# A change to a kernel

A Trainium2 kernel in Tile for eight cores. Each change is traced through the code before it is run; then its result is given, and at the end why.

## The inputs

From the reference program:

~~~python
D_MODEL = 1024
BATCH = 1
SEQ = 1024
DEPTH = 2
GRID_W = 64
CTX_LEN = 256
HEAD_DIM = 64
Q_BLOCK = 128
WINDOW = 128
ROPE_THETA = 10000.0
EPS = 1e-6
NEG_INF = -1e30
A_Q_HEADS = 8
A_KV_HEADS = 2
A_GROUP = A_Q_HEADS // A_KV_HEADS
B_HEADS = 8
B_Q_RANK = 256
B_KV_RANK = 128
B_NOPE = 64
B_ROPE = 32
B_V = 64
C_Q_HEADS = 8
C_KV_HEADS = 2
C_GROUP = C_Q_HEADS // C_KV_HEADS
D_HEADS = 4
D_V = 2 * HEAD_DIM
EVEN_SIZES = (A_Q_HEADS * HEAD_DIM, A_KV_HEADS * HEAD_DIM, A_KV_HEADS * HEAD_DIM, B_Q_RANK, B_KV_RANK, B_ROPE)
ODD_SIZES = (C_Q_HEADS * HEAD_DIM, C_KV_HEADS * HEAD_DIM, C_KV_HEADS * HEAD_DIM,
             D_HEADS * 2 * HEAD_DIM, D_HEADS * 2 * HEAD_DIM, D_HEADS * D_V)
EVEN_IN = sum(EVEN_SIZES)
ODD_IN = sum(ODD_SIZES)
MIX_WIDTH = A_Q_HEADS * HEAD_DIM + B_HEADS * B_V
FFN_HIDDEN = -(-8 * D_MODEL // (3 * 256)) * 256
N_EVEN = (DEPTH + 1) // 2
N_ODD = DEPTH // 2
kernel_name = "hybrid_diffusion_prefix_trunk"
_drawn_inputs = setup_float32
def setup_float32(seed: int = 0) -> dict:
    key = jax.random.key(0)
    ks = jax.random.split(key, 24)
    D = D_MODEL
    def nrm(k, shape, scale):
        return jax.random.normal(k, shape, jnp.float32) * scale
    return {
        "x": nrm(ks[0], (BATCH, SEQ, D), 1.0),
        "c": nrm(ks[1], (BATCH, D), 1.0),
        "ctx": nrm(ks[2], (BATCH, CTX_LEN, D), 1.0),
        "c_ctx": nrm(ks[3], (D,), 1.0),
        "ada_w": nrm(ks[4], (DEPTH, D, 6 * D), 0.5 * D ** -0.5),
        "ada_b": nrm(ks[5], (DEPTH, 6 * D), 0.02),
        "norm_g": 1.0 + nrm(ks[6], (DEPTH, 4, D), 0.1),
        "ffn_w_in": nrm(ks[7], (DEPTH, D, 2 * FFN_HIDDEN), D ** -0.5),
        "ffn_w_out": nrm(ks[8], (DEPTH, FFN_HIDDEN, D), FFN_HIDDEN ** -0.5),
        "ev_w_in": nrm(ks[9], (N_EVEN, D, EVEN_IN), D ** -0.5),
        "ev_sink": nrm(ks[10], (N_EVEN, A_Q_HEADS), 0.5),
        "ev_q_norm": 1.0 + nrm(ks[11], (N_EVEN, B_Q_RANK), 0.1),
        "ev_w_uq": nrm(ks[12], (N_EVEN, B_Q_RANK, B_HEADS * (B_NOPE + B_ROPE)), B_Q_RANK ** -0.5),
        "ev_kv_norm": 1.0 + nrm(ks[13], (N_EVEN, B_KV_RANK), 0.1),
        "ev_w_ukv": nrm(ks[14], (N_EVEN, B_KV_RANK, B_HEADS * (B_NOPE + B_V)), B_KV_RANK ** -0.5),
        "ev_w_out": nrm(ks[15], (N_EVEN, MIX_WIDTH, D), MIX_WIDTH ** -0.5),
        "od_w_in": nrm(ks[16], (N_ODD, D, ODD_IN), D ** -0.5),
        "od_qk_norm": 1.0 + nrm(ks[17], (N_ODD, 2, HEAD_DIM), 0.1),
        "od_lambda": nrm(ks[18], (N_ODD, 4, HEAD_DIM), 0.1),
        "od_subln": 1.0 + nrm(ks[19], (N_ODD, D_V), 0.1),
        "od_w_out": nrm(ks[20], (N_ODD, MIX_WIDTH, D), MIX_WIDTH ** -0.5),
    }
def setup_float32(seed=0):
    import zlib
    import numpy as np
    out = dict(_drawn_inputs(seed))
    spreads = {}
    factors = {'ev_sink': 8.0, 'ev_q_norm': 6.746, 'od_qk_norm': 8.0, 'od_subln': 4.178}
    for name, (base, spread) in spreads.items():
        noise = np.random.default_rng([zlib.crc32(name.encode()), seed]).standard_normal(out[name].shape)
        drawn = base * np.exp(spread * noise) if base else spread * noise
        out[name] = __import__('jax').numpy.asarray(drawn.astype(out[name].dtype))
    for name, factor in factors.items():
        out[name] = (out[name] * factor).astype(out[name].dtype)
    return out
def setup_inputs():
    return {k: jnp.asarray(v).astype(jnp.bfloat16) for k, v in setup_float32(0).items()}
~~~

## The kernel

This version passes the check below. Parts that the changes do not touch are left out, as marked.

~~~python
import math
from contextlib import ExitStack
import ml_dtypes
import numpy as np
import concourse.bass as bass
from concourse import mybir
BF = mybir.dt.bfloat16
F32 = mybir.dt.float32
AF = mybir.ActivationFunctionType
ALU = mybir.AluOpType
AX = mybir.AxisListType
bf16 = ml_dtypes.bfloat16
NC = 8
TX, TCX = 128, 32
T = TX + TCX
EPS = 1e-6
NEG = -1e30
GROUPS = [list(range(8))]
LAM_INIT = 0.8 - 0.6 * math.exp(-0.3)
NHID = 22
TAPS = None
def input_shard_spec():
    ax = ("core_a", "core_b", "hbm")
    return {"x": (None, ax, None), "ctx": (None, ax, None), "ada_w": (None, None, ax)}
def _const_table():
    t = np.zeros((128, 800), np.float32)
    t[:, 0:128] = np.eye(128)
    t[:, 128:256] = 1.0
    for b in range(2):
        t[b * 64:(b + 1) * 64, 256 + b * 64:256 + (b + 1) * 64] = 1.0
    t[0, 384:512] = 1.0
    t[64, 384:512] = 1.0
    for b in range(4):
        for i in range(16):
            t[b * 32 + i + 16, 512 + b * 32 + i] = -1.0
            t[b * 32 + i, 512 + b * 32 + i + 16] = 1.0
    for b in range(2):
        for i in range(8):
# ... lines 39 to 43 left out
TAB_F = 128 * 4 + 640 + 256
# ... lines 45 to 71 left out
def kernel(tc, ins, outs):
    nc = tc.nc
    es = ExitStack()
    with es:
        cst = es.enter_context(tc.sbuf_pool(name="cst", bufs=1))
        ap_ = es.enter_context(tc.sbuf_pool(name="act", bufs=1))
        wp = es.enter_context(tc.sbuf_pool(name="wp", bufs=8))
        tp = es.enter_context(tc.sbuf_pool(name="tp", bufs=2))
        pp = es.enter_context(tc.psum_pool(name="pp", bufs=2))
        _build(nc, tc, ins, outs[0], cst, ap_, wp, tp, pp)
def _build(nc, tc, ins, out, cst, act, wp, tp, pp):
    pe, dve, sc, gp = nc.tensor, nc.vector, nc.scalar, nc.gpsimd
    def tap(name, ap):
        if TAPS is None:
            return
        d = nc.dram_tensor("tap_" + name, list(ap.shape), ap.dtype, kind="Internal")
        gp.dma_start(out=d[:], in_=ap)
        TAPS.append(name)
    def mm(o, l, r, start, stop):
        return pe.matmul(o, lhsT=l, rhs=r, start=start, stop=stop)
    rr = [0]
    def small(shape, dt=F32):
        rr[0] ^= 1
        return pp.tile(shape, dt, name="psm", tag="ST" if rr[0] else "O", bufs=3 if rr[0] else 2)
    sc.preload_act_table_set("natural_log_exp_and_others")
    pid = nc.partition_id()
    VA = cst.tile([112, 128], BF, name="VA")
    CT = cst.tile([128, 800], BF, name="CT")
    ctab = nc.inline_tensor(_const_table(), "ctab")
    xin = tp.tile([128, 1024], BF, name="xin", tag="xin", bufs=1)
    cin = tp.tile([32, 1024], BF, name="cin", tag="PT", bufs=2)
    VB = cst.tile([70, 128], BF, name="VB")
    TAB = cst.tile([128, TAB_F], BF, name="TAB")
    tabd = nc.inline_tensor(_core_table(), "tabd")
    SK = cst.tile([1, 8], BF, name="SK")
    SKC = cst.tile([4, 2], BF, name="SKC")
    LMB = cst.tile([1, 4, 64], BF, name="LMB")
    sy = nc.sync
    sy.dma_start(out=VA[0:8, :], in_=ins["c"][0].rearrange("(k f) -> k f", f=128))
    sc.dma_start(out=VA[8:16, :], in_=ins["c_ctx"][:].rearrange("(k f) -> k f", f=128))
    sc.dma_start(out=VA[16:112, :], in_=ins["ada_b"][:].rearrange("l (k f) -> (l k) f", f=128))
    sy.dma_start(out=CT[:], in_=ctab[:])
    sc.dma_start(out=xin[:], in_=ins["x"][0])
    sy.dma_start(out=cin[:], in_=ins["ctx"][0])
    sc.dma_start(out=VB[0:64, :], in_=ins["norm_g"][:].rearrange("l i (k f) -> (l i k) f", f=128))
    sc.dma_start(out=VB[64:66, :], in_=ins["ev_q_norm"][0].rearrange("(k f) -> k f", f=128))
    sc.dma_start(out=VB[66:67, :], in_=ins["ev_kv_norm"][0:1, :])
    sc.dma_start(out=VB[67:68, :], in_=ins["od_subln"][0:1, :])
    sc.dma_start(out=VB[68:70, 0:64], in_=ins["od_qk_norm"][0])
    sc.dma_start(out=VB[68:70, 64:128], in_=ins["od_qk_norm"][0])
# ... lines 122 to 132 left out
    WSZ = 4352
    def wtile():
        return wp.tile([128, WSZ], BF, name="w", tag="w")
    def wview(t, off, *dims):
        n = int(np.prod(dims))
        v = t[:, off:off + n]
        if len(dims) == 2:
            return v.rearrange("p (a b) -> p a b", a=dims[0])
        if len(dims) == 3:
            return v.rearrange("p (a b c) -> p a b c", a=dims[0], b=dims[1])
        return v
    hold = [None]
    def wload(dst, src):
        d = nc.sync.dma_start(out=dst, in_=src)
        if hold[0] is not None:
            tc.add_manual_dep(d.ins, hold[0].ins.name,
                              mybir.DependencyInfo(mybir.DependencyClass.Sync, mybir.DependencyReason.DATA), reason="hold")
    def load_ada(l):
        r = []
        for hf in range(2):
            t = wtile()
            v = wview(t, 0, 8, 384)
            wload(v, ins["ada_w"][l].rearrange("(k p) n -> p k n", p=128)[:, :, hf * 384:(hf + 1) * 384])
            r.append(v)
        return r
    def load_cols(w, col_ranges, rows=1024, off=0, t=None):
        t = t if t is not None else wtile()
        k = rows // 128
        n = sum(b - a for a, b in col_ranges)
        v = wview(t, off, k, n)
        o = 0
        for a, b in col_ranges:
            wload(v[:, :, o:o + b - a], w.rearrange("(k p) n -> p k n", p=128)[:, :, a:b])
            o += b - a
        return t, v
    def load_q(w):
        t = wtile()
        raw = wview(t, 0, 8, 512)
        wload(raw, w.rearrange("(k p) n -> p k n", p=128)[:, :, 0:512])
        return raw
    def proj_q(raw, h, n, j):
        p = small([128, n])
        for k in range(8):
            for g in range(2):
                mm(p[g * 64:(g + 1) * 64, :], raw[:, k, g * 256 + j * 64:g * 256 + (j + 1) * 64], h[:, k, 0:n], k == 0, k == 7)
        return p
    def load_wout(w, perm2):
        r = []
        for hf in range(2):
            t = wtile()
            v = wview(t, 0, 8, 512)
            cs = slice(hf * 512, (hf + 1) * 512)
            for b in range(2):
                if b == 1 and not perm2:
                    wload(v[:, 4:8, :], w[512:1024, cs].rearrange("(k p) n -> p k n", p=128))
                else:
                    for g in range(2):
                        r0 = b * 512 + g * 256
                        wload(v[g * 64:(g + 1) * 64, b * 4:b * 4 + 4, :],
                              w[r0:r0 + 256, cs].rearrange("(j d) n -> d j n", d=64))
            r.append(v)
        return r
    def load_ffn(l):
        w1, w2 = [], []
        def l1(c):
            t = wtile()
            v = wview(t, 0, 8, 2, 256)
            src = ins["ffn_w_in"][l].rearrange("(k p) n -> p k n", p=128)
            for s in range(2):
                wload(v[:, :, s, :], src[:, :, s * 2816 + c * 256:s * 2816 + (c + 1) * 256])
            w1.append(v)
        def l2(c, t=None):
            t = t if t is not None else wtile()
            n = min(4, NHID - c * 4)
            v = wview(t, 0, n, 1024)
            wload(v, ins["ffn_w_out"][l][c * 512:c * 512 + n * 128, :].rearrange("(k p) n -> p k n", p=128))
            w2.append(v)
        for c in range(11):
            if c == 6:
                big = act.tile([128, 10240], BF, name="w2a", tag="GK")
                for i in range(2):
                    l2(i, big[:, i * 4096:(i + 1) * 4096])
                l2(5, act.tile([128, 2576], BF, name="w2e", tag="GC"))
            l1(c)
        for c in range(2, 5):
            l2(c)
        return w1, w2[:2] + w2[3:] + w2[2:3]
    ADA = [load_ada(0)]
    sc.dma_start(out=SK[:], in_=ins["ev_sink"][0:1, :])
    sc.dma_start(out=SKC[:], in_=ins["ev_sink"][0].rearrange("(g h) -> h g", h=4))
    sc.dma_start(out=LMB[:], in_=ins["od_lambda"][0:1, :, :])
    wei = ins["ev_w_in"][0]
    ta, WA = load_cols(wei, [(512, 768), (1024, 1184)])
    KB = act.tile([128, 8, 8 * T], BF, name="KB", tag="GK")
# ... lines 227 to 229 left out
    NGW = cst.tile([128, 4, 128], BF, name="NGW")
    gp.memset(NGW[:], 0.0)
    NGB = cst.tile([128, 8, 128], BF, name="NGB")
    gp.memset(NGB[:], 0.0)
    NGD = cst.tile([128, 4, 128], BF, name="NGD")
    gp.memset(NGD[:], 0.0)
    NGC = cst.tile([128, 4, 128], BF, name="NGC")
# ... lines 237 to 239 left out
    VAT = cst.tile([128, 112], F32, name="VAT")
    dve.tensor_copy(VAT[:], vps[:])
    e1 = tp.tile([128, 16], F32, name="e1", tag="e1", bufs=1)
# ... lines 243 to 245 left out
    SC = cst.tile([128, 2, 8], BF, name="SC")
# ... lines 247 to 250 left out
    VBT = cst.tile([128, 70], F32, name="VBT")
    sc.activation(VBT[:], vps2[:], AF.Copy)
    MOD = []
    def mods(l):
# ... lines 255 to 260 left out
        mine = tp.tile([128, 12], F32, name="mm_", tag=f"modm{l}", bufs=1)
        mi = dve.tensor_copy(mine[:], ps[:])
        ev = cst.tile([128, 8, 12], F32, name=f"modg{l}")
        with tc.collective(replica_groups=GROUPS, shared_outs=[ev[:]], sems=1, stream=f"m{l}") as cc:
            (recv,) = cc.sems
            cc.remote_dma_broadcast_einops(ev[:], mine[:], remote_sem=recv, repeat="R p f -> S p R f")
            cc.wait_inc(recv, 16, acquire=[ev[:]])
        m = cst.tile([128, 2, 48], F32, name=f"mod{l}")
        d = {"mine": mine}
        MOD.append(d)
        def part(a, b, names):
            d["done"] = dve.tensor_tensor(m[:, :, a:b].rearrange("p s (r b) -> p s r b", b=6),
# ... lines 273 to 275 left out
            for nm, i, ci, kind in names:
                o = cst.tile([128, 2, 8], F32, name=f"{nm}_{l}")
# ... lines 278 to 288 left out
        def rest():
            part(18, 48, [("G1", 1, 2, 0), ("A2", 2, 4, 1), ("G2", 3, 5, 0)])
        d["rest"] = rest
    XT = act.tile([128, 8, T], F32, name="XT")
    xb = act.tile([128, 8, T], BF, name="xb")
    SSX = act.tile([128, T], F32, name="SSX")
    for hf in range(2):
        px = pp.tile([128, 4, T], BF, name="px", tag="S", bufs=3)
# ... lines 297 to 306 left out
    hold[0] = MOD[0]["done"]
    tabi = gp.dma_start(out=TAB[:], in_=tabd[bass.ds(pid, 1), :, :].rearrange("o p f -> (o p) f"))
    _, WUKV = load_cols(ins["ev_w_ukv"][0], [(0, 1024)], rows=128, off=3328, t=ta)
    WUKV = WUKV[:, 0, :]
    WQA = load_q(wei)
    tcq, WCQ = load_cols(wei, [(768, 1024)])
    _, WUQ = load_cols(ins["ev_w_uq"][0], [(0, 768)], rows=256, off=2048, t=tcq)
    hold[0] = None
    rxi = [None]
    def order(a, b):
        tc.add_manual_dep(a.ins, b.ins.name,
                          mybir.DependencyInfo(mybir.DependencyClass.NoSync, mybir.DependencyReason.DATA), reason="act table")
    def rstd_of(ss, n, d, P=128, dt=BF):
        ln = tp.tile([P, n], F32, name="ln", tag="ln")
        sc.activation(ln[:], ss, AF.Ln, scale=1.0 / d, bias=EPS)
        r = tp.tile([P, n], dt, name="rs", tag="rs")
        rxi[0] = sc.activation(r[:], ln[:], AF.Exp, scale=-0.5)
        return r
    def bc(ap, k):
        return ap.unsqueeze(1).to_broadcast([ap.shape[0], k, ap.shape[1]])
    GX = act.tile([128, 8, T], BF, name="GX")
    lastp = [None]
    def expand_gate(G):
        e_ = gp.tensor_copy(GX[:, :, 0:TX], G[:, 0, :].unsqueeze(2).to_broadcast([128, 8, TX]))
        order(e_, lastp[0])
        gp.tensor_copy(GX[:, :, TX:T], G[:, 1, :].unsqueeze(2).to_broadcast([128, 8, TCX]))
    def modulate(xn, r, A, B, n):
        h = act.tile([128, 8, T], BF, name="hT", tag="hT", bufs=2)
        t = tp.tile([128, 8, T], BF, name="nt", tag="nt", bufs=1)
# ... lines 336 to 348 left out
    def warm(n, after=None, lhs=None):
        bk = pp.tile([128, 512], F32, name="warm", tag="O")
        for i in range(n):
            w = mm(bk[:], lhs if lhs is not None else ident, CT[:, 0:512], True, True)
            if after is not None:
                order(w, after)
    def norm_first(A, B):
        sq = tp.tile([128, 8, T], BF, name="sq", tag="sq", bufs=1)
        sc.activation(sq[:, 0:4, :], xb[:, 0:4, :], AF.Square)
        dve.tensor_tensor(sq[:, 4:8, :], xb[:, 4:8, :], xb[:, 4:8, :], ALU.mult)
        ss = small([128, T])
        for k in range(8):
            mm(ss[:], ones, sq[:, k, :], k == 0, k == 7)
        r = rstd_of(ss[:], T, 1024)
        dve.tensor_copy(SSX[:], ss[:])
        return modulate(xb[:], r, A, B, T)
    def resid_norm(pm, G, n, A, B, to_ffn):
        yg = act.tile([128, 8, T], BF, name="yg", tag="yg")
        st = pp.tile([128, 3, n], F32, name="st3", tag="ST", bufs=3)
        for m in range(8):
            p = pm(m)
            w3 = tp.tile([128, 3, n], BF, name="w3", tag="w3", bufs=3)
# ... lines 371 to 381 left out
        a = tp.tile([128, n], F32, name="sa", tag="sa", bufs=1)
# ... lines 383 to 388 left out
        u = tp.tile([128, 8, T], BF, name="sq", tag="sq", bufs=1)
        xn = tp.tile([128, 8, T], BF, name="xn", tag="xin", bufs=1)
# ... lines 391 to 405 left out
    def out_proj(w, mixT, G, n, A, B):
        def pm(m):
            p = small([128, n])
            for k in range(8):
                mm(p[:], w[m // 4][:, k, (m % 4) * 128:(m % 4) * 128 + 128], mixT[:, k, 0:n], k == 0, k == 7)
            return p[:]
        return resid_norm(pm, G, n, A, B, True)
    def ffn(w1, w2, h, n, tail, mid):
        hh = act.tile([128, NHID, T], BF, name="hh", tag="hh")
        last = None
        for j in range(NHID):
# ... lines 417 to 426 left out
            sg = tp.tile([128, n], F32, name="sg", tag="sg", bufs=3)
            last = sc.activation(sg[:], pg[:], AF.Silu)
            dve.tensor_tensor(hh[:, j, 0:n], sg[:], pu[:], ALU.mult)
        pl = sc.preload_act_table_set("natural_log_exp_and_others")
        tc.add_manual_dep(pl.ins, last.ins.name,
                          mybir.DependencyInfo(mybir.DependencyClass.NoSync, mybir.DependencyReason.DATA), reason="act table")
        return tail(w2, hh)
    def ffn_out(G, n, A, B):
        def run(w2, hh):
            per = 3
            banks = [pp.tile([128, per, n], F32, name="f2", tag="S", bufs=3) for _ in range(3)]
            KO = 16
            def f2(m, k):
                mm(banks[m // per][:, m % per, :], w2[k // 4][:, k % 4, m * 128:(m + 1) * 128], hh[:, k, 0:n],
                   k == 0 and m % per == 0, k == NHID - 1 and (m == 7 or m % per == per - 1))
            for k in range(KO):
                for m in range(8):
                    f2(m, k)
            def pm(m):
                if m % per == 0:
                    for mm_ in range(m, min(m + per, 8)):
                        for k in range(KO, NHID):
                            f2(mm_, k)
                return banks[m // per][:, m % per, :]
            return resid_norm(pm, G, n, A, B, False)
        return run
    FQ = 4
    FM = 128 // FQ
    FS = [slice(f * FM, (f + 1) * FM) for f in range(FQ)]
    streams = [0]
    prb = cst.tile([1, 4], BF, name="prb")
    def probe(src, i):
        return gp.tensor_copy(prb[0:1, i:i + 1], src)
    def gather(dst, src):
        streams[0] += 1
        with tc.collective(replica_groups=GROUPS, shared_outs=[dst], sems=1, stream=f"g{streams[0]}") as cc:
            (recv,) = cc.sems
            cc.remote_dma_broadcast_einops(dst, src, remote_sem=recv, repeat="R p f -> S p R f")
            cc.wait_inc(recv, 16, acquire=[dst])
    def final_prep(G):
        xlo = tp.tile([128, 8, TX], BF, name="xlo", tag="sq", bufs=1)
        gp.tensor_tensor(xlo[:], XT[:, :, 0:TX], xb[:, :, 0:TX], ALU.subtract)
        xrow = act.tile([128, FQ, 1024 // FQ], F32, name="xrow", tag="KBc")
        grow = act.tile([128, 1024 // FQ], F32, name="grow", tag="GV")
        comb = tp.tile([128, FQ, FM], F32, name="comb", tag="comb", bufs=1)
        for f in FS:
            gp.tensor_copy(comb[f], ident[f, f].unsqueeze(1).to_broadcast([FM, FQ, FM]))
        kq = 8 // FQ
        for a in range(FQ):
            if a * kq % 4 == 0:
                px = small([128, 512])
            for i in range(kq):
                o = (a * kq + i) % 4 * 128
                for src, st in ((xb, True), (xlo, False)):
                    for f in range(FQ):
                        mm(px[FS[f], o:o + 128], src[:, f * kq + i, a * FM:(a + 1) * FM], ident, st, not st)
            if (a + 1) * kq % 4 == 0:
                w = 4 // kq
                dve.tensor_copy(xrow[:, a + 1 - w:a + 1, :], px[:].rearrange("p (a n) -> p a n", a=w))
        pg = small([128, kq * 128])
        for k in range(8):
            dg = tp.tile([128, 128], BF, name="dg", tag="dg")
            dve.tensor_scalar(dg[:], ident, G[:, 0, k:k + 1], None, ALU.mult)
            mm(pg[FS[k // kq], (k % kq) * 128:(k % kq) * 128 + 128], ones[:, 0:FM], dg[:], True, True)
        sc.activation(grow[:], pg[:], AF.Copy)
        return xrow, grow, comb
    def ffn_final(xrow, grow, comb):
        def run(w2, hh):
            n = 1024 // FQ
            for a in range(FQ):
                b = pp.tile([128, n], F32, name="f2", tag="S", bufs=3)
                for k in range(NHID):
                    for f in range(FQ):
                        mm(b[FS[f], :], hh[:, k, a * FM:(a + 1) * FM], w2[k // 4][:, k % 4, f * n:(f + 1) * n],
                           k == 0, k == NHID - 1)
                jq = tp.tile([128, 512], BF, name="junk", tag="junk", bufs=1)
                ssq = tp.tile([128, 1], F32, name="ssq2", tag="ssq2")
                sc.activation(jq[:, 0:n], b[:], AF.Square, accum_out=ssq[:])
                ps = small([128, 1])
                mm(ps[:], comb[:].rearrange("p a b -> p (a b)"), ssq[:], True, True)
                r = rstd_of(ps[:], 1, 1024, dt=F32)
                t = tp.tile([128, n], F32, name="ft", tag="PT", bufs=2)
                dve.scalar_tensor_tensor(t[:], b[:], r[:], grow[:], ALU.mult, ALU.mult)
                ro = tp.tile([128, n], BF, name="ro", tag="ro")
                dve.tensor_tensor(ro[:], t[:], xrow[:, a, :], ALU.add)
                gt = wtile()
                GO = wview(gt, 0, 8, n)
                gather(GO, ro[:])
                for f in range(FQ):
                    eng = nc.sync if f % 2 == 0 else sc
                    eng.dma_start(out=out[0, :, f * n:(f + 1) * n].rearrange("(r a p) c -> a p r c", r=8, a=FQ)[a],
                                  in_=GO[FS[f]])
        return run
    def proj(wcols, h, M, n, nk=8):
        p = small([M, n])
        for k in range(nk):
            mm(p[:], wcols(k), h[:, k, 0:n], k == 0, k == nk - 1)
        return p
    def rope(raw, nt, cos, sin, pr, dst, P0=0, P=128):
        for i0 in range(0, nt, 4):
            n = min(4, nt - i0)
            rp = pp.tile([128, n, TX], F32, name="rp", tag="S", bufs=3)
            mm(rp[P0:P0 + P], pr, raw[:, i0:i0 + n, 0:TX], True, True)
            t1 = tp.tile([128, 4, TX], BF, name="t1", tag="t1")
            t2 = tp.tile([128, 4, TX], BF, name="t2", tag="t2")
            v1, v2 = t1[P0:P0 + P, 0:n, :], t2[P0:P0 + P, 0:n, :]
            dve.tensor_tensor(v1, raw[:, i0:i0 + n, 0:TX], bc(cos, n), ALU.mult)
            dve.tensor_tensor(v2, rp[P0:P0 + P], bc(sin, n), ALU.mult)
            dve.tensor_tensor(dst[:, i0:i0 + n, 0:TX], v1, v2, ALU.add)
# ... lines 536 to 540 left out
    kraw = tp.tile([128, 1, T], BF, name="kraw", tag="kraw", bufs=1)
    sc.activation(kraw[:, 0, :], p[:], AF.Copy)
    SA = act.tile([128, 320], BF, name="SA")
    p = proj(lambda k: WA[:, k, 128:256], h, 128, T)
    vaT = tp.tile([128, T], BF, name="vaT", tag="vaT", bufs=1)
# ... lines 546 to 552 left out
    GA = act.tile([128, 8, 322], BF, name="GA", tag="GC")
    gather(GA[:, :, 0:320], SA[:])
    p = proj(lambda k: WA[:, k, 256:384], h, 128, T)
    sqk = tp.tile([128, T], BF, name="sqk", tag="sqk")
# ... lines 557 to 560 left out
    ckv = act.tile([128, T], BF, name="ckv")
    dve.scalar_tensor_tensor(ckv[:], p[:], VBT[:, 66:67], r[:], ALU.mult, ALU.mult)
    pk = pp.tile([128, T], F32, name="pk", tag="S", bufs=3)
    for k in range(8):
        mm(pk[64:96, :], WA[:, k, 384:416], h[:, k, :], k == 0, k == 7)
    per = tp.tile([128, 1, T], BF, name="per", tag="per", bufs=1)
    sc.activation(per[64:96, 0, :], pk[64:96, :], AF.Copy)
    rope(per[64:96], 1, cosB, sinB, permB, per[64:96], 64, 32)
    KBs = act.tile([97, 8, T], BF, name="KBs", tag="qbig")
# ... lines 570 to 579 left out
    VBs = act.tile([128, 8 * 65 + 32], BF, name="VBs")
# ... lines 581 to 585 left out
    dve.tensor_copy(VBs[:, 520:552], ckv[:, TX:T])
    gather(KB[0:97], KBs[:].rearrange("p h t -> p (h t)"))
    VG = act.tile([128, 8, 552], BF, name="VG", tag="GV")
    gather(VG[:], VBs[:])
    qA = act.tile([128, 4, T], BF, name="qA", tag="qA")
    qraw = tp.tile([128, 4, T], BF, name="qraw", tag="qraw", bufs=1)
# ... lines 592 to 595 left out
    qAc = act.tile([128, 128], BF, name="qAc")
    dve.tensor_copy(qAc[:].rearrange("p (j q) -> p j q", j=4), qraw[:, :, TX:T])
    SKF = cst.tile([128, 8], F32, name="SKF")
# ... lines 599 to 601 left out
    NSK8 = cst.tile([128, 8], F32, name="NSK8")
    dve.tensor_scalar(NSK8[:], SKF[:], -8.0, None, ALU.mult)
    SKCF = cst.tile([128, 2], F32, name="SKCF")
# ... lines 605 to 607 left out
    NSKC8 = cst.tile([128, 2], F32, name="NSKC8")
    dve.tensor_scalar(NSKC8[:], SKCF[:], -8.0, None, ALU.mult)
    prev = (pid + 7) % 8
    nxt = (pid + 1) % 8
    KW = act.tile([128, 2, 128], BF, name="KW")
    VAg = act.tile([128, 5, 2, 65], BF, name="VAg")
    gp.memset(VAg[:, :, :, 64:65], 1.0)
    for i, sl in enumerate((prev, nxt)):
        dve.tensor_copy(KW[:, i, :], GA[:, bass.ds(sl, 1), 0:128].rearrange("p o f -> p (o f)"))
        dve.tensor_copy(VAg[:, i, :, 0:64],
                        GA[:, bass.ds(sl, 1), 128:256].rearrange("p o (g d) -> p (o g) d", g=2))
    dve.tensor_copy(VAg[:, 4, :, 0:64], SA[:, 128:256].rearrange("p (g d) -> p g d", g=2))
    KAc = act.tile([128, 256], BF, name="KAc")
    dve.tensor_copy(KAc[:].rearrange("p (r t) -> p r t", r=8), GA[:, :, 256:288])
    VAc = act.tile([128, 256], BF, name="VAc")
# ... lines 623 to 627 left out
    cq = act.tile([128, 2, T], BF, name="cq")
    qB = act.tile([128, 8, T], BF, name="qB", tag="qB2")
    dve.memset(qB[96:128], 0.0)
    def fill_cq(i):
        def run():
            p = proj(lambda k: WCQ[:, k, i * 128:(i + 1) * 128], h, 128, T)
            if i == 0:
                fill_cq.sq = tp.tile([128, 2, T], BF, name="sqq", tag="sqq", bufs=1)
            sc.activation(fill_cq.sq[:, i, :], p[:], AF.Square)
            dve.tensor_scalar(cq[:, i, :], p[:], VBT[:, 64 + i:65 + i], None, ALU.mult)
        return run
    def fill_cqn():
        ss = small([128, T])
        for i in range(2):
            mm(ss[:], ones, fill_cq.sq[:, i, :], i == 0, i == 1)
        r = rstd_of(ss[:], T, 256)
        dve.tensor_tensor(cq[:], cq[:], bc(r[:], 2), ALU.mult)
    def fill_qb(h0):
        def run():
            for hd in range(h0, h0 + 2):
                p = proj(lambda k: WUQ[:, k, hd * 96:(hd + 1) * 96], cq, 96, T, nk=2)
                if hd % 2:
                    dve.tensor_copy(qB[0:96, hd, :], p[:])
                else:
                    sc.activation(qB[0:96, hd, :], p[:], AF.Copy)
        return run
    def fill_rope(h0):
        return lambda: rope(qB[64:96, h0:h0 + 4], 4, cosB, sinB, permB, qB[64:96, h0:h0 + 4], 64, 32)
    FILL0 = [fill_cq(0), fill_cq(1), fill_cqn, lambda: None, fill_qb(0), fill_qb(2), fill_rope(0), fill_qb(4), fill_qb(6), fill_rope(4)]
    mix = act.tile([128, 8, T], BF, name="mixT", tag="mixT")
    def qm_of(NW, j):
        pq = pp.tile([128, 128], F32, name="pq", tag="S", bufs=3)
        mm(pq[:], NW[:, j, :], ident, True, True)
        qm = tp.tile([128, 128], BF, name="qm", tag="qm", bufs=3)
        sc.activation(qm[:], pq[:], AF.Copy)
        return qm
    GS = [slice(0, 64), slice(64, 128)]
    class Unit:
        W = 64
# ... lines 667 to 670 left out
        def pv(self, s):
            if s == 0:
                self.O = pp.tile([128, 2, self.W + 1], F32, name="O", tag="O")
            ch = self.pv_chunks(s)
            for i, (o, l, r) in enumerate(ch):
                mm(o(self.O), l, r, s == 0 and i == 0, s == self.nST - 1 and i == len(ch) - 1)
        def finish(self):
            O = self.O
            rl = tp.tile([128, 2], F32, name="rl", tag="rl", bufs=3)
            if self.sink is not None:
                dve.tensor_tensor(rl[:], O[:, :, self.W], self.sink[:], ALU.add)
                dve.reciprocal(rl[:], rl[:])
            else:
                dve.reciprocal(rl[:], O[:, :, self.W])
            self.mx = self.normalize(O, rl)
        def normalize(self, O, rl):
            mx = tp.tile([128, 128], BF, name="mx", tag="mx", bufs=3)
            dve.tensor_tensor(mx[:].rearrange("p (g d) -> p g d", g=2), O[:, :, 0:64],
                              rl[:].unsqueeze(2).to_broadcast([128, 2, 64]), ALU.mult)
            return mx
        def put(self):
            pt = pp.tile([128, 128], BF, name="pt", tag="O")
            pe.transpose(pt[:], self.mx[:], ident)
            self.store(pt)
        def store(self, pt):
            sc.activation(mix[:, self.tile_j, 0:TX], pt[:], AF.Copy)
        def new_max(self, n):
            self.mp = tp.tile([128, 2, n], F32, name="mp", tag="mp", bufs=4)
        def new_pt(self):
            self.PT = tp.tile([128, 2, 1280], BF, name="PT", tag="PT", bufs=2)
        def exp(self, st, dst):
            sc.activation(dst, st, AF.Exp, scale=self.scale)
    def bank(tag):
        return pp.tile([128, 512], F32, name="bk" + tag, tag=tag, bufs=3)
    def run_units(units, fill=(), rate=1, LEAD=9, LAG=2):
        S = [(u, p) for u in units for p in range(u.nS)]
        start, k = [], 0
        for u in units:
            start.append(k)
            k += u.nS
        sp = [0]
        fp = [0]
        def filler(upto):
            while fp[0] < min(upto, len(fill)):
                fp[0] += 1
                fill[fp[0] - 1]()
        def emit_s(upto):
            while sp[0] < min(upto, len(S)):
                u, p = S[sp[0]]
                filler(u.need)
                n = u.s(p)
                sp[0] += n
                if p + n == u.nS:
                    u.neg()
        steps = [(ui, st) for ui, u in enumerate(units) for st in range(u.nST)]
        qdone = [False] * len(units)
        puts = []
        def qm(ui):
            if ui < len(units) and not qdone[ui]:
                emit_s(start[ui] + units[ui].nS)
                units[ui].qm()
                qdone[ui] = True
        with tc.manual_schedule(engines={mybir.EngineType.PE}):
            for i in range(len(steps) + LAG):
                if i < len(steps):
                    ui, st = steps[i]
                    u = units[ui]
                    qm(ui)
                    if st >= u.nST - 2:
                        nx = ui + 1
                        if nx < len(units) and sp[0] >= start[nx] + units[nx].nS:
                            qm(nx)
                    u.st(st)
                    x = i + LEAD
                    if x < len(steps):
                        xu, xs = steps[x]
                        tgt = start[xu] + -(-(xs + 1) * units[xu].nS // units[xu].nST)
                    else:
                        tgt = len(S)
                    emit_s(tgt)
                    filler(fp[0] + rate)
# ... lines 752 to 755 left out
                if i >= LAG:
                    ui, st = steps[i - LAG]
                    units[ui].pv(st)
                    if st == units[ui].nST - 1:
                        units[ui].finish()
                        puts.append((i + units[ui].delay, units[ui]))
            for t in puts:
                t[1].put()
    KAP = [KW[:, 0, :], KW[:, 1, :], KAc[:, 0:128], KAc[:, 128:256]]
    def skt(NW, cols, skf):
        t = tp.tile([128, 2], F32, name="skt", tag="skt", bufs=3)
        dve.scalar_tensor_tensor(t[:], NW, 0.125, skf, ALU.mult, ALU.add)
        e = tp.tile([128, 2], F32, name="ske", tag="ske", bufs=3)
        sc.activation(e[:], t[:], AF.Exp)
        return e
    class UnitA(Unit):
        nS, nST = 4, 4
        def __init__(self, j):
            self.j = self.tile_j = j
        def s(self, p):
            j = self.j
            if p == 0:
# ... lines 778 to 783 left out
                for g in range(2):
                    junk = tp.tile([128, 512], BF, name="junk", tag="junk", bufs=1)
# ... lines 786 to 794 left out
        def neg(self):
            j = self.j
            m2 = tp.tile([128, 2], F32, name="m2", tag="m2", bufs=3)
            dve.tensor_tensor(m2[:], self.mp[:, :, 0], self.mp[:, :, 1], ALU.max)
            nw = NGW[:, j, 0:65:64]
            dve.scalar_tensor_tensor(nw, m2[:], -1.0, NSK8[:, j:j + 5:4], ALU.mult, ALU.min)
            self.sink = skt(nw, None, SKF[:, j:j + 5:4])
        def qm(self):
            self.qmt = qm_of(NGW, self.j)
# ... lines 804 to 825 left out
        def pv_chunks(self, s):
            gs, cs = [s % 2], (range(4) if s < 2 else [4])
            return [(lambda O, g=g: O[:, g, :], self.PT[:, g, c * 128:(c + 1) * 128], VAg[:, c, g, :]) for g in gs for c in cs]
    class UnitAc(Unit):
        nS = nST = 1
        def s(self, p):
            self.b = [bank("S") for _ in range(2)]
            for g in range(2):
                mm(self.b[g][:, 0:256], qAc[GS[g], :], KAc[GS[g], :], True, True)
            return 1
        def neg(self):
            m2 = tp.tile([128, 2], F32, name="m2", tag="m2", bufs=3)
            for g in range(2):
                dve.tensor_reduce(m2[:, g:g + 1], self.b[g][:, 0:256], AX.X, ALU.max)
            nw = NGC[:, 0, 0:65:64]
            dve.scalar_tensor_tensor(nw, m2[:], -1.0, NSKC8[:], ALU.mult, ALU.min)
            self.sink = skt(nw, None, SKCF[:])
        def qm(self):
            self.qmt = qm_of(NGC, 0)
        def st(self, s):
            self.new_pt()
            bk = [bank("ST") for _ in range(2)]
            for g in range(2):
                mm(bk[g][:, 0:256], sel[GS[g], :], bc(self.qmt[GS[g], :], 2), True, False)
            for c in range(2):
                for g in range(2):
                    mm(bk[g][:, c * 128:(c + 1) * 128], KAc[GS[g], c * 128:(c + 1) * 128], qAc[GS[g], :], False, c == 1)
            for g in range(2):
                self.exp(bk[g][:, 0:256], self.PT[:, g, 0:256])
        def pv_chunks(self, s):
            return [(lambda O, g=g: O[:, g, :], self.PT[:, g, c * 128:(c + 1) * 128], VAg[:, 2 + c, g, :])
                    for g in range(2) for c in range(2)]
        def store(self, pt):
            sc.activation(mix[:, 0:4, TX:T], pt[:].rearrange("p (h q) -> p h q", h=4), AF.Copy)
    SB = (64 + 32) ** -0.5
    KBv = KB[:].rearrange("p r (h t) -> p r h t", h=8)
    VGv = VG[:, :, 0:520].rearrange("p r (h e) -> p r h e", h=8)
    VCg = act.tile([128, 2, 8, 65], BF, name="VCg")
    gp.memset(VCg[:, :, :, 64:65], 1.0)
    CKc = act.tile([128, 256], BF, name="CKc")
    hold[0] = probe(VG[0:1, 0, 0:1], 0)
    dve.tensor_copy(CKc[:].rearrange("p (r t) -> p r t", r=8), VG[:, :, 520:552])
    WO0 = load_wout(ins["ev_w_out"][0], True)
    ADA.append(load_ada(1))
    F0 = load_ffn(0)
    wod = ins["od_w_in"][0]
# ... lines 872 to 878 left out
    KBc = act.tile([128, 8, 256], BF, name="KBc", tag="KBc")
    def fill_kbc(h0):
        return lambda: gp.tensor_copy(KBc[:, h0:h0 + 4].rearrange("p h (r t) -> p r h t", r=8), KBv[:, :, h0:h0 + 4, TX:T])
    def ctx_values(c):
        def run():
            pv = small([128, 512])
            mm(pv[:].rearrange("p (h e) -> p h e", h=8), CKc[:, c * 128:(c + 1) * 128], wk[:, :, 64:128], True, True)
            dve.tensor_copy(VCg[:, c, :, 0:64], pv[:].rearrange("p (h e) -> p h e", h=8))
        return run
    FILL0 += [fill_kbc(0), fill_kbc(4), ctx_values(0), ctx_values(1)]
    class UnitBc(Unit):
# ... lines 890 to 892 left out
        def s(self, p):
            self.b = bank("S")
            for hd in range(8):
                q0 = (hd % 4) * 32
                g = hd // 4
                mm(self.b[q0:q0 + 32, g * 256:g * 256 + 256], qB[0:128, hd, TX:T], KBc[0:128, hd, :], True, True)
            return 1
        def neg(self):
            dve.tensor_reduce(NGC[:, 1:3, 96], self.b[:].rearrange("p (g f) -> p g f", g=2), AX.X, ALU.max, negate=True)
        def qm(self):
            pq = pp.tile([128, 2, 128], F32, name="pq", tag="S", bufs=3)
            for g in range(2):
                mm(pq[:, g, :], NGC[:, 1 + g, :], ident, True, True)
            sc.activation(qB[96:97, :, TX:T], pq[96:97].rearrange("p g (h q) -> p (g h) q", h=4), AF.Copy)
        def st(self, s):
            self.new_pt()
            b = bank("ST")
            for hd in range(8):
                for c in range(2):
                    mm(b[:, (hd * 2 + c) * 32:(hd * 2 + c + 1) * 32], KBc[0:128, hd, c * 128:(c + 1) * 128],
                       qB[0:128, hd, TX:T], True, True)
            self.exp(b[:], self.PT[:, 0, 0:512])
        def pv(self, s):
            self.O = pp.tile([128, 2, 65], F32, name="O", tag="O")
            for hd in range(8):
                q0 = (hd % 4) * 32
                for c in range(2):
                    mm(self.O[q0:q0 + 32, hd // 4, :], self.PT[:, 0, (hd * 2 + c) * 32:(hd * 2 + c + 1) * 32],
                       VCg[:, c, hd, :], c == 0, c == 1)
        def store(self, pt):
            sc.activation(mix[:, 4:8, TX:T], pt[:].rearrange("p (h q) -> p h q", h=4), AF.Copy)
    class Unit5(Unit):
        nS = nST = 5
        def kxi(self, g, i):
            return self.kx(g, 4 * i, 4 * i + 4) if i < 2 else self.kc(g)
        def gi(self, s):
            return (s % 2, s // 2) if self.paired else (s // 2, s % 2)
# ... lines 930 to 946 left out
        def neg(self):
            dve.tensor_reduce(self.ncol_ap(), self.mp[:], AX.X, ALU.max, negate=True)
        def kap(self, g, c):
            return self.k1(g, c) if c < 8 else self.kc(g)[:, (c - 8) * 128:(c - 7) * 128]
        def st(self, s):
            if s == 0:
# ... lines 953 to 981 left out
        def pv_chunks(self, s):
            if s < 4 or self.paired:
                g, i = self.gi(s)
                lst = [(g, 4 * i + c) for c in range(4 if i < 2 else 2)]
            else:
                lst = [(g, 8 + c) for g in range(2) for c in range(2)]
            return [(lambda O, g=g: O[:, g, :], self.PT[:, g, c * 128:(c + 1) * 128], self.v(g, c)) for g, c in lst]
    class UnitB(Unit5):
        paired = False
        scale = SB
        def __init__(self, j):
            self.hds, self.tile_j, self.j = (j, 4 + j), 4 + j, j
        def q(self, g):
            return qB[:, self.hds[g], 0:TX]
        def qx(self, g):
            return qB[:, self.hds[g], 0:TX]
        def kx(self, g, a, b):
            return KBv[:, a:b, self.hds[g], 0:TX]
        def kc(self, g):
            return KBc[:, self.hds[g], :]
        def kap(self, g, c):
            hd = self.hds[g]
            return KBv[:, c, hd, 0:TX] if c < 8 else KBc[:, hd, (c - 8) * 128:(c - 7) * 128]
        def v(self, g, c):
            hd = self.hds[g]
            return VGv[:, c, hd, :] if c < 8 else VCg[:, c - 8, hd, :]
        def ncol_ap(self):
            return NGB[:, self.j:self.j + 5:4, 96]
        def qm(self):
            pq = pp.tile([128, 2, 128], F32, name="pq", tag="S", bufs=3)
            for g in range(2):
                mm(pq[:, g, :], NGB[:, self.hds[g], :], ident, True, True)
            sc.activation(qB[96:97, self.j:self.j + 5:4, 0:TX], pq[96:97], AF.Copy)
# ... lines 1015 to 1020 left out
    def mid0():
        mods(1)
        MOD[1]["rest"]()
        expand_gate(MOD[0]["G2"])
    h = ffn(F0[0], F0[1], h2, T, lambda w2, hh: ffn_out(MOD[0]["G2"], T, MOD[1]["A1"], MOD[1]["B1"])(w2, hh), mid0)
    tap("x0", XT[:])
    def head_norm(raw, n, gcol, dst):
        sqk = tp.tile([128, T], BF, name="sqk", tag="sqk")
        sc.activation(sqk[:, 0:n], raw[:], AF.Square)
        ss = pp.tile([128, n], F32, name="ssh", tag="S", bufs=3)
        mm(ss[:], blk, sqk[:, 0:n], True, True)
        r = rstd_of(ss[:], n, 64)
        dve.scalar_tensor_tensor(dst, raw[:], VBT[:, gcol:gcol + 1], r[:], ALU.mult, ALU.mult)
    p = proj(lambda k: W1C[:, k, 0:128], h, 128, T)
    kraw = tp.tile([128, 1, T], BF, name="kraw", tag="kraw", bufs=1)
    head_norm(p, T, 69, kraw[:, 0, :])
    p = proj(lambda k: W1C[:, k, 128:256], h, 128, T)
    vT = tp.tile([128, T], BF, name="vaT", tag="vaT", bufs=1)
    sc.activation(vT[:], p[:], AF.Copy)
    SCc = act.tile([128, 322], BF, name="SCc")
# ... lines 1041 to 1048 left out
    GC = act.tile([128, 8, 322], BF, name="GC", tag="GC")
    gather(GC[:], SCc[:])
    SD = act.tile([128, 1284], BF, name="SD", tag="qbig")
    kdx = SD[:, 0:512].rearrange("p (h t) -> p h t", h=4)
# ... lines 1053 to 1056 left out
    qraw = tp.tile([128, 4, T], BF, name="qraw", tag="qraw", bufs=1)
# ... lines 1058 to 1062 left out
    for j in range(4):
        p = proj(lambda k: W1VD[:, k, j * 128:(j + 1) * 128], h, 128, T)
        vT = tp.tile([128, T], BF, name="vdT", tag="vdT")
# ... lines 1066 to 1070 left out
    GD = act.tile([128, 8, 1284], BF, name="GD", tag="GK")
    gather(GD[:], SD[:])
    qC = act.tile([128, 4, TX], BF, name="qC", tag="qA")
    qraw = tp.tile([128, 4, T], BF, name="qraw", tag="qraw", bufs=1)
# ... lines 1075 to 1078 left out
    qD = act.tile([128, 4, TX], BF, name="qD", tag="qB2")
    def fill_qd(j):
        def run():
            if j == 0:
                fill_qd.raw = tp.tile([128, 4, T], BF, name="qraw", tag="qraw", bufs=1)
            p = proj(lambda k: W1QD[:, k, j * 128:(j + 1) * 128], h, 128, TX)
            sc.activation(fill_qd.raw[:, j, 0:TX], p[:], AF.Copy)
        return run
    FILL1 = [fill_qd(j) for j in range(4)] + [lambda: rope(fill_qd.raw[:], 4, cosA, sinA, perm, qD[:])]
    lt = tp.tile([1, 2, 64], F32, name="lt", tag="lt", bufs=1)
    dve.tensor_tensor(lt[:], LMB[:, 0:4:2, :], LMB[:, 1:4:2, :], ALU.mult)
    l2 = tp.tile([1, 2], F32, name="l2", tag="l2", bufs=1)
    dve.tensor_reduce(l2[:], lt[:], AX.X, ALU.add)
    l3 = tp.tile([1, 2], F32, name="l3", tag="l3", bufs=1)
    sc.activation(l3[:], l2[:], AF.Exp)
    l4 = tp.tile([1, 2], F32, name="l4", tag="l4", bufs=1)
    dve.tensor_tensor(l4[:, 0:1], l3[:, 1:2], l3[:, 0:1], ALU.subtract)
    dve.tensor_scalar(l4[:, 0:1], l4[:, 0:1], -LAM_INIT, None, ALU.add)
    onesf = cst.tile([1, 128], F32, name="onesf")
# ... lines 1098 to 1100 left out
    NLAM = cst.tile([128, 1], F32, name="NLAM")
    dve.tensor_copy(NLAM[:], ps[:])
    SUBL = cst.tile([128, 1], F32, name="SUBL")
    dve.tensor_scalar(SUBL[:], VBT[:, 67:68], 1.0 - LAM_INIT, None, ALU.mult)
    VCc = act.tile([128, 2, 2, 65], BF, name="VCc")
    gp.memset(VCc[:, :, :, 64:65], 1.0)
    VCd = act.tile([128, 2, 4, 129], BF, name="VCd", tag="GV")
    gp.memset(VCd[:, :, :, 128:129], 1.0)
    GDv = GD[:]
    KCc = act.tile([128, 2, 256], BF, name="KCc")
    dve.tensor_copy(KCc[:].rearrange("p h (r t) -> p r h t", r=8), GC[:, :, 128:192].rearrange("p r (h t) -> p r h t", h=2))
    KDc = act.tile([128, 8, 256], BF, name="KDc", tag="KBc")
# ... lines 1113 to 1117 left out
    def fill_kdc():
        dve.tensor_copy(KDc[:, 0:4].rearrange("p h (r t) -> p r h t", r=8),
                        GD[:, :, 512:640].rearrange("p r (h t) -> p r h t", h=4))
        sc.activation(KDc[:, 4:8].rearrange("p h (r t) -> p r h t", r=8),
                      GD[:, :, 640:768].rearrange("p r (h t) -> p r h t", h=4), AF.Copy)
    def fill_vcd(c):
        def run():
            pv = small([128, 4, 128], BF)
            for j in range(4):
                pe.transpose(pv[:, j, :], KDc[:, 4 + j, c * 128:(c + 1) * 128], ident)
            sc.activation(VCd[:, c, :, 0:128], pv[:], AF.Copy)
        return run
    FILL1 += [lambda: None] * 6 + [fill_kdc, lambda: None, fill_vcd(0), fill_vcd(1)]
    F1 = load_ffn(1)
    mix = act.tile([128, 8, T], BF, name="mixT", tag="mixT")
    GCv = GC[:, :, 192:322].rearrange("p r (g e) -> p r g e", g=2)
    GDx = GD[:, :, 768:1284].rearrange("p r (h e) -> p r h e", h=4)
    class UnitC(Unit5):
        paired = True
        nS = nST = 6
        def __init__(self, j):
            self.tile_j = self.j = j
        def q(self, g):
            return qC[GS[g], self.j, :]
        def kx(self, g, a, b):
            return GC[GS[g], a:b, 0:128]
        def k1(self, g, c):
            return GC[GS[g], c, 0:128]
        def kc(self, g):
            return KCc[GS[g], 0, :]
        def v(self, g, c):
            return GCv[:, c, g, :] if c < 8 else VCc[:, c - 8, g, :]
        def ncol_ap(self):
            return NGW[:, self.j, 0:65:64]
        def qm(self):
            self.qmt = qm_of(NGW, self.j)
    class UnitD(Unit5):
        paired = True
        nS = nST = 6
        W = 128
        delay = 5
        need = 15
        def __init__(self, j):
            self.tile_j, self.j = 4 + j, j
        def q(self, g):
            return qD[GS[g], self.j, :]
        def kx(self, g, a, b):
            return GD[GS[g], a:b, self.j * 128:(self.j + 1) * 128]
        def k1(self, g, c):
            return GD[GS[g], c, self.j * 128:(self.j + 1) * 128]
        def kc(self, g):
            return KDc[GS[g], self.j, :]
        def v(self, g, c):
            return GDx[:, c, self.j, :] if c < 8 else VCd[:, c - 8, self.j, :]
        def ncol_ap(self):
            return NGD[:, self.j, 0:65:64]
        def qm(self):
            self.qmt = qm_of(NGD, self.j)
        def normalize(self, O, rl):
            dve.tensor_tensor(rl[:, 1:2], rl[:, 1:2], NLAM[:], ALU.mult)
            od = tp.tile([128, 128], F32, name="od", tag="od")
            dve.tensor_scalar(od[:], O[:, 0, 0:128], rl[:, 0:1], None, ALU.mult)
            od2 = tp.tile([128, 128], F32, name="od2", tag="od2")
            dve.scalar_tensor_tensor(od2[:], O[:, 1, 0:128], rl[:, 1:2], od[:], ALU.mult, ALU.add)
            osq = tp.tile([128, 128], F32, name="osq", tag="osq")
            oss = tp.tile([128, 1], F32, name="oss", tag="oss")
            sc.activation(osq[:], od2[:], AF.Square, accum_out=oss[:])
            r = rstd_of(oss[:], 1, 128, dt=F32)
            odn = tp.tile([128, 128], BF, name="odn", tag="odn")
            dve.tensor_scalar(odn[:], od2[:], r[:], None, ALU.mult)
            return odn
        def store(self, pt):
            sc.activation(mix[:, 4 + self.j, 0:TX], pt[:], AF.Copy, scale=SUBL[:])
    run_units([UnitC(j) for j in range(4)] + [UnitD(j) for j in range(4)], FILL1, LEAD=10)
    tap("mix1", mix[:, :, 0:TX])
    h2 = out_proj(WO1, mix, MOD[1]["G1"], TX, MOD[1]["A2"], MOD[1]["B2"])
    fin = []
    ffn(F1[0], F1[1], h2, TX, lambda w2, hh: ffn_final(*fin)(w2, hh), lambda: fin.extend(final_prep(MOD[1]["G2"])))
~~~

## The check

Each version is built for the chip and then run in the instruction-level simulator with its race detector on. The run must end, and the outputs must be finite and agree with the reference within bounds. A version can fail by a data race, a semaphore race, a deadlock, NaN or inf, wrong values, a read of memory that it has not written, or a refusal by the build. The simulator fills memory that was never written with NaN and refuses most reads of bytes that still belong to an earlier tile. Tile gives a tile its slot at its first write; tiles of one tag take their slots in the order in which the code first writes them, while other ready work may be reordered; a deadlock over slots is found when the kernel is built. The race detector takes semaphore waits and drains, with what follows from them, as order. Queue order serves between TensorE's matmuls and transposes, except in the row-tile case below; on another engine it does not order a compute instruction's write after an earlier compute instruction's read, whatever the distance. It also counts as data races, when nothing orders them, two engines on one PSUM bank and 32-partition quadrant, reads included; two matmuls from different row tiles of one tiling mode into one bank and quadrant; and two Pool instructions in which different Q7 cores both read or both write the same 16 partitions, the cores being counted from each operand's start partition. A wait on an engine's compute instruction covers its earlier compute instructions. Most reads of SBUF or PSUM bytes last written under another tensor's name are refused, padding included.

## Change 1, to the kernel above

~~~diff
--- before.py
+++ after.py
@@ -4,6 +4,8 @@
 import numpy as np
 import concourse.bass as bass
 from concourse import mybir
+from concourse.libnrt import PhysicalAddress
+from concourse.replica_groups import get_dma_mask_from_physical, logical_to_physical_core_id
 BF = mybir.dt.bfloat16
 F32 = mybir.dt.float32
 AF = mybir.ActivationFunctionType
@@ -19,6 +21,7 @@
 LAM_INIT = 0.8 - 0.6 * math.exp(-0.3)
 NHID = 22
 TAPS = None
+NARMS = 512
 def input_shard_spec():
     ax = ("core_a", "core_b", "hbm")
     return {"x": (None, ax, None), "ctx": (None, ax, None), "ada_w": (None, None, ax)}
@@ -463,6 +466,23 @@
             (recv,) = cc.sems
             cc.remote_dma_broadcast_einops(dst, src, remote_sem=recv, repeat="R p f -> S p R f")
             cc.wait_inc(recv, 16, acquire=[dst])
+    def to_rank0(gos, ros):
+        with tc.collective(replica_groups=GROUPS, shared_outs=gos, sems=len(gos), stream="fin") as cc:
+            for arm in tc.SwitchCoreId([mybir.EngineType.Pool], n=NARMS):
+                def engines(frm):
+                    return get_dma_mask_from_physical(frm, to)
+                chip = arm.logical - arm.logical % 8
+                phys = [logical_to_physical_core_id(chip + r, arm.node_id_4, trn_type="TRN2") for r in range(8)]
+                to = phys[0]
+                pa = PhysicalAddress.from_phys(to, node_id=arm.node_id_4)
+                rank = arm.logical % 8
+                for a, (g, ro) in enumerate(zip(gos, ros)):
+                    cc.remote_dma(g[:, rank, :], ro[:], remote_sem=cc.sems[a], pid=pa.pnc, routing_id=pa.rid,
+                                  dma_engine_mask=engines(phys[rank]))
+                if rank == 0:
+                    total = sum(engines(p).bit_count() for p in phys)
+                    for a, g in enumerate(gos):
+                        cc.wait_inc(cc.sems[a], total, acquire=[g])
     def final_prep(G):
         xlo = tp.tile([128, 8, TX], BF, name="xlo", tag="sq", bufs=1)
         gp.tensor_tensor(xlo[:], XT[:, :, 0:TX], xb[:, :, 0:TX], ALU.subtract)
@@ -493,6 +513,7 @@
     def ffn_final(xrow, grow, comb):
         def run(w2, hh):
             n = 1024 // FQ
+            ros, gos = [], []
             for a in range(FQ):
                 b = pp.tile([128, n], F32, name="f2", tag="S", bufs=3)
                 for k in range(NHID):
@@ -507,15 +528,17 @@
                 r = rstd_of(ps[:], 1, 1024, dt=F32)
                 t = tp.tile([128, n], F32, name="ft", tag="PT", bufs=2)
                 dve.scalar_tensor_tensor(t[:], b[:], r[:], grow[:], ALU.mult, ALU.mult)
-                ro = tp.tile([128, n], BF, name="ro", tag="ro")
+                ro = tp.tile([128, n], BF, name="ro", tag="ro", bufs=FQ)
                 dve.tensor_tensor(ro[:], t[:], xrow[:, a, :], ALU.add)
+                ros.append(ro)
                 gt = wtile()
-                GO = wview(gt, 0, 8, n)
-                gather(GO, ro[:])
+                gos.append(wview(gt, 0, 8, n))
+            to_rank0(gos, ros)
+            for a in range(FQ):
                 for f in range(FQ):
                     eng = nc.sync if f % 2 == 0 else sc
                     eng.dma_start(out=out[0, :, f * n:(f + 1) * n].rearrange("(r a p) c -> a p r c", r=8, a=FQ)[a],
-                                  in_=GO[FS[f]])
+                                  in_=gos[a][FS[f]])
         return run
     def proj(wcols, h, M, n, nk=8):
         p = small([M, n])
~~~

### Trace

1. Hunks in order.
 - Imports: `PhysicalAddress`, `get_dma_mask_from_physical`, `logical_to_physical_core_id`.
 - `NARMS = 512`: the arm count for a Pool switch.
 - `to_rank0`: one collective, `sems=len(gos)` = 4, stream "fin". Each arm holds four `cc.remote_dma` into `g[:, rank, :]`. `cc.wait_inc` is issued under `if rank == 0`.
 - `ffn_final`: new lists `ros`, `gos`; tag "ro" goes from 2 slots to `bufs=FQ` = 4. Four tiles of tag "w" are still taken, now collected in `gos`. The four `gather` calls go, with their waits. A second loop issues the sixteen output DMAs from `gos[a][FS[f]]`.

2. Does the closure `engines` use `to` before it is bound? It is defined above `to = phys[0]`, but first called in the `dma_engine_mask=` argument, after the assignment. Python looks up the cell at the call, so the name is bound, per arm.

3. Shapes. `n = 1024 // FQ` = 256. `ro` is [128, 256] bf16. `wview(gt, 0, 8, n)` covers 8 x 256 = 2048 of 4352 elements, so `g[:, rank, :]` is [128, 256], 512 bytes per partition at offset 512 x rank. Rank 0 writes bytes 0 to 511, rank 3 writes 1536 to 2047, rank 7 writes 3584 to 4095. The eight senders cover the view once, without overlap. Source and destination are both SBUF and both bf16, which suits a DMA.

4. Can the four `ro` tiles stay live together? With `bufs=FQ`, a = 0..3 take four slots, and no fifth is asked for, so the first three need no release before the send. Tag "ro" grows by 2 x 512 bytes = 1 KiB per partition, small. With two slots the third `ro` would have depended on a send that stands later in the code; the added slots remove that cycle.

5. Slots of the four `gt`. `load_ffn(1)` takes tag "w" eleven times in `l1` and three times in `l2` (c = 2, 3, 4), as printed. The last eight are l1 c = 6 to 10 and l2 c = 2 to 4. With eight slots, the four new tiles can take those of l1 c = 6 to 9 if slots go round in order. Those are read by the hidden-layer matmuls, which finish before `hh` is complete, so the slots come free. Whatever slot is chosen, every "w" slot has held earlier weight tiles. No slot cycle appears here.

6. Semaphore count on rank 0. In the removed gather, the wait was for 16. The new one is `total = sum(engines(p).bit_count() for p in phys)`, matched to one increment per selected engine from each of eight senders, with one semaphore per `a`. Senders for a = 0 increment only `cc.sems[0]`, so completions for a = 1 cannot fill its count. The Trainium skill's DMA page warns that two in-flight DMAs sharing one semaphore may let a wait pass early; within one `a`, waiting for the full sum of all eight closes that. How `remote_dma` posts its increments under a mask is not printed.

7. Ordering of `ro` to the send. `ro` is written by VectorE, and the remote DMA takes `ro[:]` as a source operand inside the collective, so Tile records a read after the write. The Pool queue issues the DMAs only after that dependency. Every core sends all four pieces.

8. Who writes `gos` on rank 0? Destination `pid=pa.pnc, routing_id=pa.rid` come from `to = phys[0]`. All eight senders, rank 0 included, write rank 0's copy. `acquire=[g]` follows the total, and then the output DMAs read a fully written view. Rank 0 is consistent.

9. Who writes `gos` on rank 1? Every `remote_dma` in its arm has the same address `to`, with the slice `rank`. On rank 1 the send for a = 0 lands in rank 0's `g[:, 1, :]`, not in its own. The same holds for rank 4 and for rank 7. No other line writes `gos[a]`: no memset, no load, no copy. So on seven cores no byte of the four views is written under the new tile's name.

10. Are those views read there? The second loop stands outside `to_rank0`, with no rank test: `eng.dma_start(out=out[0, :, f * n:(f + 1) * n]..., in_=gos[a][FS[f]])`. First trip a = 0, f = 0 on rank 1: SyncE reads partitions 0 to 31, 4096 bytes each. Middle trip a = 1, f = 2 reads partitions 64 to 95; last trip a = 3, f = 3 reads 96 to 127 by ScalarE's queue. All sixteen execute on all eight cores.

11. Could `shared_outs=gos` count as the write? It declares destinations for dependency tracking and slot allocation; it moves no byte into ranks 1 to 7. The removed `gather` did have a broadcast into each core, followed by a wait with `acquire=[dst]` on each core. Now `cc.wait_inc` with `acquire=[g]` is in the rank 0 arm only, so the other cores neither receive nor acquire. Their bytes still hold the weights of an earlier "w" tile, which is a read of bytes last written under another tensor's name.

12. Could the non-zero cores hang first? They carry no wait on `cc.sems`, so nothing there waits for an increment that never comes. Rank 0's wait is fed by sends that do not depend on any output DMA. The stale reads are reachable.

13. Would the values matter if the read were allowed? `out` on ranks 1 to 7 would be filled with finite weight values. That is a later consequence; the read itself comes first.

14. Weighing. The certain fault, on every schedule, is the read of `gos[a][FS[f]]` on ranks 1 to 7, whose bytes still belong to earlier weight tiles. Doubt remains over whether the simulator treats a declared shared output as owned on every core, and over whether only rank 0's output is compared; with ownership granted everywhere, wrong values or a pass would be left. The forecast is a refused read of memory that still holds another tile's data.

Verdict before the run: it reads memory that it has not written, or goes out of bounds (chance of passing: 14 in 100).

### Result

The version read memory that it had not written, or went out of bounds.

~~~text
concourse.bass_interp.WorkerFailure: Worker process crashed during simulation: 2 (exit code 1), 5 (exit code 1), 6 (exit code 1), 7 (exit code 1)
Worker 2 raised RuntimeError: Attempt to read data for sbuf tensor w_4488 (id: 436) accessed memory that's potentially conflicting with
- w_2779 (line 138, id: 301)
~~~

## Why change 1 failed

Another version passed the same check. Against the failing version (the hunks that bear on the fault; one other is left out):

~~~diff
--- before.py
+++ after.py
@@ -466,9 +466,9 @@
             (recv,) = cc.sems
             cc.remote_dma_broadcast_einops(dst, src, remote_sem=recv, repeat="R p f -> S p R f")
             cc.wait_inc(recv, 16, acquire=[dst])
-    def to_rank0(gos, ros):
+    def to_rank0(gos, ros, n):
         with tc.collective(replica_groups=GROUPS, shared_outs=gos, sems=len(gos), stream="fin") as cc:
-            for arm in tc.SwitchCoreId([mybir.EngineType.Pool], n=NARMS):
+            for arm in tc.SwitchCoreId([mybir.EngineType.Pool, mybir.EngineType.SP], n=NARMS):
                 def engines(frm):
                     return get_dma_mask_from_physical(frm, to)
                 chip = arm.logical - arm.logical % 8
@@ -483,6 +483,10 @@
                     total = sum(engines(p).bit_count() for p in phys)
                     for a, g in enumerate(gos):
                         cc.wait_inc(cc.sems[a], total, acquire=[g])
+                    for a, g in enumerate(gos):
+                        for f in range(FQ):
+                            sy.dma_start(out=out[0, :, f * n:(f + 1) * n].rearrange("(r a p) c -> a p r c", r=8, a=FQ)[a],
+                                         in_=g[FS[f]])
     def final_prep(G):
         xlo = tp.tile([128, 8, TX], BF, name="xlo", tag="sq", bufs=1)
         gp.tensor_tensor(xlo[:], XT[:, :, 0:TX], xb[:, :, 0:TX], ALU.subtract)
@@ -533,12 +539,16 @@
                 ros.append(ro)
                 gt = wtile()
                 gos.append(wview(gt, 0, 8, n))
-            to_rank0(gos, ros)
-            for a in range(FQ):
-                for f in range(FQ):
-                    eng = nc.sync if f % 2 == 0 else sc
-                    eng.dma_start(out=out[0, :, f * n:(f + 1) * n].rearrange("(r a p) c -> a p r c", r=8, a=FQ)[a],
-                                  in_=gos[a][FS[f]])
+            bks = []
+            with tc.manual_schedule(engines={mybir.EngineType.PE}):
+                for a in range(FQ):
+                    bks.append(pp.tile([128, n], F32, name="f2", tag="S", bufs=3))
+                    products(a, 0, HEAD)
+                    if a:
+                        finish(a - 1)
+                    products(a, HEAD, NHID)
+                finish(FQ - 1)
+            to_rank0(gos, ros, n)
         return run
     def proj(wcols, h, M, n, nk=8):
         p = small([M, n])
~~~

The four `cc.remote_dma(g[:, rank, :], ro[:], ..., pid=pa.pnc, routing_id=pa.rid, ...)` of every arm go to one core, `to = phys[0]`. On the other seven cores nothing writes the new tag "w" tiles. Yet the loop after `to_rank0(gos, ros)` ran on all cores: `in_=gos[a][FS[f]]`. The announced total stands only under `if rank == 0`; for a reader after the join the other arms are padded up to the largest, so these cores' DMAs can proceed without data. Their bytes still belong to an earlier weight tile, and the read is refused: `w_4488` conflicts with `w_2779`. Workers 2, 5, 6 and 7 are named. The deciding rule, that a read of bytes last written under another tensor's name is refused, comes from the check and the message.

The repair deletes that loop and issues the DMAs under `if rank == 0`, with SP added to the switch. The stale read is gone: a cure. The refusal is the simulator's; unrefused, seven cores would store stale weights in `out`. Whether that harms is unclear, since the repair writes `out` on rank 0 alone and passes, and whether the cores share it is not printed. In the original kernel `gather` pushed every piece to every core, and each core announced the count of 16, for which its output DMAs waited.

The trace in hindsight. Steps 9 and 10 decided it: seven cores read tiles that no line writes there. Two steps are false. Step 11: "the other cores neither receive nor acquire"; they receive nothing, but the join pads their count to the largest, so readers after it do have a count. Step 12: "They carry no wait on `cc.sems`"; a reader after the join waits for that largest count, and the padding, not the lack of a wait, prevents a hang. The finding survives both. Recounted and right: 512 bytes per piece, 4096 per partition, fourteen "w" tiles in `load_ffn(1)`. Step 6's increments per mask rested on unprinted code. The result settles step 14's doubt about ownership: declaring `shared_outs` does not make the bytes written. The repaired version's pass shows that rank 0's `out` suffices.

To carry over. When a broadcast to all cores becomes a send to one, check that every later read of the destination is also confined to the receiving core; a count padded at the join lets the other cores read bytes that nobody wrote under that tile's name.
